# A change to a kernel

A Trainium2 kernel in raw Bass. Each change is traced through the code before it is run; then its result is given, and at the end why.

## The inputs

From the reference program:

~~~python
D_MODEL = 1024
BATCH = 1
SEQ = 512
DEPTH = 1
N_META = 16
D_MIX = 2 * D_MODEL
D_SSD = D_MIX // 2
SSD_HEAD_DIM = 64
SSD_HEADS = D_SSD // SSD_HEAD_DIM
SSD_GROUPS = 2
SSD_HEADS_PER_GROUP = SSD_HEADS // SSD_GROUPS
SSD_STATE = 128
SSD_CONV = 4
SSD_CHUNK = 256
D_XBC = D_SSD + 2 * SSD_GROUPS * SSD_STATE
D_S5 = D_MIX - D_SSD
S5_GROUP_WIDTH = 16
S5_GROUPS = D_S5 // S5_GROUP_WIDTH
S5_STATE = 64
D_FF = 4 * D_MODEL
D_IN_PROJ = D_SSD + D_XBC + SSD_HEADS + D_S5
NORM_EPS = 1e-5
DT_MIN = 0.001
DT_MAX = 0.1
_first_inputs = first_inputs
_narrow_inputs = first_inputs
DEPTH_2 = 2
CTX_LEN = 256
GRID_W = 64
CONV_DIM = 512
CONV_K = 31
NA_HEADS = 8
HEAD_DIM = 64
NA_DIM = NA_HEADS * HEAD_DIM
NA_KH_MAX = 8
NA_KW = 16
ROPE_THETA = 10000.0
FFN_DIM = 2816
FFN_CONV_K = 3
N_BRANCH = 2
EPS = 1e-6
GLU_END = 2 * CONV_DIM
QKV_END = GLU_END + 3 * NA_DIM
IN_DIM = QKV_END + N_BRANCH * D_MODEL
_drawn_inputs = setup_inputs
def setup_inputs(seed=0):
    out = dict(first_inputs(seed))
    for name, value in second_inputs(seed + 1).items():
        if name != "x":
            out[name + "_2"] = value
    return out
def setup_inputs(seed=0):
    import zlib
    import numpy as np
    out = dict(_drawn_inputs(seed))
    spreads = {}
    factors = {'lam_re': 6.675,
     'ctx_2': 2.748,
     'norm1_g_2': 8.0,
     'conv_dw_b_2': 8.0,
     'conv_ln_g_2': 8.0,
     'conv_ln_b_2': 8.0,
     'na_rpb_2': 8.0,
     'norm2_g_2': 6.392,
     'ffn_dw_b_2': 6.896,
     'final_norm_g_2': 2.837}
    for name, (base, spread) in spreads.items():
        noise = np.random.default_rng([zlib.crc32(name.encode()), seed]).standard_normal(out[name].shape)
        drawn = base * np.exp(spread * noise) if base else spread * noise
        out[name] = jnp.asarray(drawn.astype(out[name].dtype))
    for name, factor in factors.items():
        out[name] = (out[name] * factor).astype(out[name].dtype)
    return out
~~~

## The kernel

This version passes the check below. Parts that the changes do not touch are left out, as marked.

~~~python
import itertools
import math
import numpy as np
import concourse.bass as bass
import concourse.mybir as mybir
from concourse.alu_op_type import AluOpType as ALU
F32 = mybir.dt.float32
F32R = mybir.dt.float32r
ACT = mybir.ActivationFunctionType
AX = mybir.AxisListType
P = 128
DM = 1024
NT = DM // P
SEQ, N_META = 512, 16
TM = SEQ + N_META
HALF = TM // 2
SSD_HEADS, HEAD, STATE = 16, 64, 128
XBC_TILES = (DM + 4 * STATE) // P
CHUNK = 128
NCH = 5
# ... lines 21 to 41 left out
R = 4
CREDIT = 4
U_U, U_DT, U_XBC, U_Z = 0, 8, 9, 21
U_OUT1, U_GLU, U_OUT2, U_FF = 29, 37, 53, 61
# ... lines 46 to 69 left out
CONST = {"ident": 0, "ones": 128, "ones512": 256, "tri": 384, "rot": 512, "cos": 640, "sin": 1152, "keep": 1664}
NCONST = 1664 + NCH * CHUNK
class Steps:
    def __init__(self, sem, names, first=0):
        self.sem, self.names, self.n = sem, names, len(names)
# ... lines 75 to 81 left out
    def past(self, step, i=0, back=0):
        return (i + (self.first + CREDIT - back)) * self.n + self.names.index(step) + 1
def build(nc, A, out, ud, yd, pd):
# ... lines 85 to 98 left out
    O_H, O_HC, O_X = 48 * K, 64 * K, 72 * K
    res = at("res", [P, NT, SEQ], O_H)
    resc = at("resc", [P, NT, CTX], O_HC)
    XB = NT * TM * 4
    xhi = at("xhi", [P, NT, TM], O_X, F32R)
    x1 = at("x1", [P, NT, TM], O_X)
    xlo = at("xlo", [P, NT, TM], O_X + XB, F32R)
    O_HH = O_X + 2 * XB
    O_HL = O_HH + 16 * K
    hhi = at("hhi", [P, NT, SEQ], O_HH, F32R)
    h1 = at("h1", [P, NT, SEQ], O_HH)
    hlo = at("hlo", [P, NT, SEQ], O_HL, F32R)
# ... lines 111 to 121 left out
    SC = O_KC + 8 * K
    ps = nc.alloc_psum_tensor("ps", [P, 8, 512], F32)
    ident = cst[:, CONST["ident"]:CONST["ident"] + P]
    ones = cst[:, CONST["ones"]:CONST["ones"] + P]
# ... lines 126 to 133 left out
    def colr(name, n, k=0):
        return vec[:, VEC[name][0] + k:VEC[name][0] + k + n]
# ... lines 136 to 138 left out
    unit_done = [sem(f"unit_done{s}") for s in range(R)]
    acc_free = [sem(f"acc_free{s}") for s in range(R)]
# ... lines 141 to 144 left out
    def slot(g, i=0, rb=0):
        return g % R, g // R + i * rb
# ... lines 147 to 156 left out
    def loop(eng, n, body):
        if n == 1:
            body(0)
        else:
            with eng.Fori(0, n) as i:
                body(i)
# ... lines 163 to 166 left out
    def split_hi(act, g, i=0, rb=0):
        if g >= N_UNITS or whole(g):
            return
        s, rnd = slot(g, i, rb)
        act.wait_ge(landed[s], (raw_round(g, i, rb) + 1) * 16)
        act.wait_ge(unit_done[s], rnd + 1)
        act.activation(whi[:, s], wraw[:, s], ACT.Copy).then_inc(hi_done[s], 1)
# ... lines 174 to 176 left out
        s, rnd = slot(g, i, rb)
        pool.wait_ge(hi_done[s], split_round(g, i, rb) + 1)
        pool.tensor_tensor(wlo[:, s], wraw[:, s], whi[:, s].bitcast(F32), ALU.subtract).then_inc(lo_done[s], 1)
    def pool_units(pool, U, n, per=4):
# ... lines 181 to 184 left out
    def act_units(act, U, n, per=4):
# ... lines 186 to 199 left out
    def pe_unit(pe, g, i, rb, xh, xl, T, nk=8, dual=False, wide=False, c0=0, more=None):
        s, rnd = slot(g, i, rb)
        (here if whole(g) else hi_split)(pe, g, i, rb)
        pe.wait_ge(acc_free[s], rnd + 1)
        def product(w, x, kt, start, stop):
            parts = [(s + R * (kt // 4), 0, T)] if dual else parts_of(s, T, wide)
            for bank, a, b in parts:
                last = pe.matmul(ps[:, bank, 0:b - a], w[:, s, kt], x[:, kt, c0 + a:c0 + b], start=start, stop=stop)
            if more:
                last = second(pe, s, w, more[x is xl], kt, start, stop)
            return last
        if whole(g):
            for kt in range(nk):
                last = product(wraw, xh, kt, kt % 4 == 0 if dual else kt == 0, kt % 4 == 3 if dual else kt == nk - 1)
            last.then_inc(unit_done[s], 1)
            return
        for kt in range(nk):
            product(whi, xh, kt, kt % 4 == 0 if dual else kt == 0, False)
            product(whi, xl, kt, False, False)
        lo_split(pe, g, i, rb)
        for kt in range(nk):
            last = product(wlo, xh, kt, False, kt % 4 == 3 if dual else kt == nk - 1)
        last.then_inc(unit_done[s], 1)
    def second(pe, s, w, part, kt, start, stop):
        return pe.matmul(ps[:, R + s, 0:CTX], w[:, s, kt], part[:, kt], start=start, stop=stop)
    def pe_quad(pe, g, i, rb, xh, xl, T, nk=8, hi=None, lo=None, wide=False, c0=0, more=None, between=None, held=None):
        tail = nk - 2
        def product(j, w, x, kt, start=False, stop=False):
# ... lines 228 to 233 left out
        if whole(g):
            for kt in range(tail):
                if hi is not None:
                    hi(pe, kt)
                for j in range(R):
                    if kt == 0:
                        here(pe, g + j, i, rb)
                        pe.wait_ge(acc_free[slot(g + j, i, rb)[0]], slot(g + j, i, rb)[1] + 1)
# ... lines 242 to 244 left out
            for j in range(R):
# ... lines 246 to 249 left out
                last.then_inc(unit_done[slot(g + j, i, rb)[0]], 1)
            return
        for kt in range(tail):
            if hi is not None:
                hi(pe, kt)
            for j in range(R):
                if kt == 0:
                    hi_split(pe, g + j, i, rb)
                    pe.wait_ge(acc_free[slot(g + j, i, rb)[0]], slot(g + j, i, rb)[1] + 1)
                product(j, whi, xh, kt, start=kt == 0)
            if lo is not None:
                lo(pe, kt)
            for j in range(R):
                product(j, whi, xl, kt)
            if kt:
                for j in range(R):
# ... lines 266 to 271 stand in the diff
                if j == 0 and hi is not None:
                    hi(pe, kt)
                product(j, whi, xh, kt)
                product(j, wlo, xh, kt)
                if j == 0 and lo is not None:
                    lo(pe, kt)
                last = product(j, whi, xl, kt, stop=kt == nk - 1)
            if slot(g + j)[0] != held:
                last.then_inc(unit_done[slot(g + j, i, rb)[0]], 1)
    def read_out(g, i=0, rb=0, back=0):
        return slot(g, i, rb)[1] + 2 - back
# ... lines 283 to 285 left out
    NS = SC + 32 * K
    nsq = at("nsq", [P, 2, TM], NS)
    nacc = at("nacc", [P, TM], NS + 8 * TM)
    nrs = at("nrs", [P, TM], NS + 12 * TM)
    ntt = at("ntt", [P, 2, TM], NS + 16 * TM)
    nst = at("nst", [P, 2, 5], NS + 24 * TM)
    n_sq, n_acc, n_sum, n_root, n_rec, n_row, n_t, n_hi, n_lo, n_fin = (
        steps("norm_square", "sq"), steps("norm_squares_added", "acc"), steps("norm_sum", "sum"),
# ... lines 294 to 300 left out
    def norm_square(act, n, kt, src, T, ready):
        ready(act, kt)
        if kt >= 2 or n:
            act.wait_ge(n_acc.sem, n_acc.past("acc", squares(n) + kt - 2))
        act.activation(nsq[:, kt % 2, 0:T], src(kt), ACT.Square).then_inc(n_sq.sem, 1)
    def norm_add(dve, n, kt, T):
        a = nacc[:, 0:T]
        dve.wait_ge(n_sq.sem, n_sq.past("sq", squares(n) + kt))
        if kt == 0:
            if n:
                dve.wait_ge(n_sum.sem, n_sum.past("sum", n - 1))
            dve.tensor_copy(a, nsq[:, 0, 0:T]).then_inc(n_acc.sem, 1)
        else:
            dve.drain()
            dve.tensor_tensor(a, a, nsq[:, kt % 2, 0:T], ALU.add).then_inc(n_acc.sem, 1)
    def norm_act(act, n, T, eps, split=True, shift=None, dst=None, sums=6, one=False):
        norm_root_act(act, n, T, eps, sums)
        if T > 512:
            act.wait_ge(n_row.sem, n_row.past("row", n))
            act.activation(flat(nrs[:, 0:T], T), ps[:, 6:8, 0:HALF], ACT.Copy).then_inc(n_root.sem, 1)
        if split:
            for kt in range(NT):
                norm_hi_act(act, n, kt, T, shift, dst, one)
    def norm_root_act(act, n, T, eps, sums=6):
        act.wait_ge(n_sum.sem, n_sum.past("sum", n))
        tail = T % P
        if T > P:
            ins = act.activation(nst[:, 0, 0:T // P], ps[:, sums, 0:T // P], ACT.Sqrt, bias=col(eps))
        if tail:
# ... lines 330 to 338 stand in the diff
    def norm_sums_pe(pe, n, T, bank=6):
        pe.wait_ge(n_acc.sem, n_acc.past("acc", squares(n) + NT - 1))
        for j, w in token_tiles(T):
            last = pe.matmul(ps[0:w, bank, j:j + 1], nacc[:, j * P:j * P + w], ones[:, 0:1], start=True, stop=True)
        last.then_inc(n_sum.sem, 1)
    def norm_rows_pe(pe, n, T):
        pe.wait_ge(n_rec.sem, n_rec.past("rec", n))
        for j, w in token_tiles(T):
            for lo, hi in [(j * P, j * P + w)] if T <= 512 or j != 2 else [(256, 264), (264, 384)]:
                bank, at0 = (7, 0) if T <= 512 else (6, 0) if lo < HALF else (7, HALF)
                last = pe.matmul(ps[:, bank, lo - at0:hi - at0], nst[0:w, 1, j:j + 1].to_broadcast([w, P]),
                                 ident[0:w, lo - j * P:hi - j * P], start=True, stop=True)
        last.then_inc(n_row.sem, 1)
    def norm_dve(dve, n, src, T, gain, split=True, shift=None, dst=None, one=False):
        norm_rec_dve(dve, n, T)
        if split:
            norm_scale_dve(dve, n, src, T, gain, shift, dst, one)
        else:
            norm_in_place_dve(dve, n, src, T, gain)
    def norm_rec_dve(dve, n, T):
        dve.wait_ge(n_root.sem, n_root.past("root", n + (1 if n else 0)))
        tail = T % P
        if T > P:
            ins = dve.reciprocal(nst[:, 1, 0:T // P], nst[:, 0, 0:T // P])
        if tail:
            ins = dve.reciprocal(nst[0:tail, 1, T // P:T // P + 1], nst[0:tail, 0, T // P:T // P + 1])
        ins.then_inc(n_rec.sem, 1)
    def norm_row_dve(dve, n, T):
        if T > 512:
            dve.wait_ge(n_root.sem, n_root.past("root", 1))
            return nrs[:, 0:T]
        dve.wait_ge(n_row.sem, n_row.past("row", n))
        return ps[:, 7, 0:T]
    def norm_in_place_dve(dve, n, src, T, gain):
        r = norm_row_dve(dve, n, T)
        for kt in range(NT):
            dve.scalar_tensor_tensor(src(kt), src(kt), gain(kt), r, ALU.mult, ALU.mult).then_inc(n_fin.sem, 1)
        dve.drain()
    def norm_scale_dve(dve, n, src, T, gain, shift=None, dst=None, one=False, also=None):
# ... lines 378 to 381 left out
        def scaled(kt):
            dve.scalar_tensor_tensor(t(kt), src(kt), gain(kt), r, ALU.mult, ALU.mult).then_inc(n_t.sem, 1)
        scaled(0)
        for kt in range(NT):
# ... lines 386 to 388 left out
            dve.wait_ge(n_hi.sem, n_hi.past("hi", h0 + kt))
            if not one:
                b = shift(kt) if shift else 0.0
                dve.scalar_tensor_tensor(ylo[:, kt, 0:T], t(kt), b, yhi[:, kt, 0:T].bitcast(F32),
                                         ALU.add, ALU.subtract).then_inc(n_lo.sem, 1)
            if also:
                also(kt)
# ... lines 396 to 407 stand in the diff
    TB = O_KC
    xin = at("xin", [P, NT, TM], O_HH)
    cin = at("cin", [P, 2, 3 + TM + 1], O_HH)
    cac = at("cac", [P, 2, TM], O_HH + 8 * (TM + 4))
    zs = at("zs", [P, NT, SEQ], O_HL)
    xbc = at("xbc", [P, XBC_TILES, NCH * CHUNK], SC + 4 * NT * TM)
    ad = at("ad", [16, 2, NCH * CHUNK], TB)
# ... lines 415 to 430 left out
        pe_quad(pe, U_U, 0, 0, xhi, xlo, TM, wide=True, **normed("mix"))
        loop_u(U_U + R, 1, TM)
        pe_unit(pe, U_DT, 0, 0, xhi, xlo, TM, wide=True)
        loop_u(U_XBC, 3, TM)
        loop_u(U_Z, 2, SEQ, N_META)
    def proj_act(act):
        for m in range(NT):
            s, rnd = slot(U_U + m)
            act.wait_ge(unit_done[s], rnd + 2)
            if m >= 2:
                act.wait_ge(s_uw[m % 2], 16 * (m // 2))
            act.activation(uk[:, m % 2].rearrange("p k (a c) -> p a c k", a=2),
                           ps[:, 2 * s:2 * s + 2, 0:HALF].rearrange("p a (c k) -> p a c k", k=LB), ACT.Copy).then_inc(acc_free[s], 1)
            split_hi(act, U_U + m + R)
            act.wait_ge(acc_free[s], read_out(U_U + m))
            act.dma_start(ud[m], uk[:, m % 2].rearrange("p k c -> p (k c)")).then_inc(s_uw[m % 2], 16)
        s, rnd = slot(U_DT)
        act.wait_ge(unit_done[s], rnd + 2)
# ... lines 449 to 456 left out
        def silu(m):
            act.wait_ge(s_conv.sem, s_conv.past("conv", m))
            act.activation(xbc[:, m, FRONT:], cac[:, m % 2], ACT.Silu).then_inc(s_xbc.sem, 1)
        for m in range(XBC_TILES):
            s, rnd = slot(U_XBC + m)
            act.wait_ge(unit_done[s], rnd + 2)
# ... lines 463 to 574 left out
    d_min, d_yv, d_xe, d_cb, d_wm, d_sv = (steps("ssd_clamped", "min"), steps("ssd_y_read", "yv"), steps("ssd_x_to_end", "xe"),
# ... lines 576 to 578 left out
    d_ce, d_gp, d_gd, d_sq = (steps("ssd_c_scaled", "ce"), steps("ssd_gated", "g"), steps("ssd_last_gated", "g"),
                              steps("ssd_squares", "sq"))
    d_ph, d_pp = sem("s5_phases_kept"), sem("s5_last_phases_kept")
    def chunk(c):
        return slice(c * CHUNK, (c + 1) * CHUNK)
# ... lines 584 to 618 left out
    def ssd_y_pe(pe, c, g):
        i = 2 * (c - 1) + g
        pe.wait_ge(d_wm.sem, d_wm.past("wm", i))
# ... lines 622 to 631 left out
        pe.wait_ge(d_bt.sem, d_bt.past("bt", c))
        for g in range(2):
            last = pe.matmul(ps[:, g], btok[:, g], xe[:, group(g)].rearrange("p a b -> p (a b)"), start=True, stop=True)
        last.then_inc(d_st.sem, 1)
# ... lines 636 to 642 stand in the diff
        ssd_prologue_pe(pe)
        ssd_turn_pe(pe, 0)
        for c in range(1, NCH):
# ... lines 646 to 666 left out
            if c < NCH - 1:
                ssd_state_pe(pe, c)
            ada(9, 12)
# ... lines 670 to 683 stand in the diff
        act.wait_ge(d_ce.sem, d_ce.past("ce", 2 * (c - 1) + q // 2, 2))
        act.activation(eb[:, heads_of(q)], ps[:, 4 + q % 2].rearrange("p (h l) -> p h l", h=4), ACT.Exp).then_inc(d_eb.sem, 1)
    def ssd_decay_act(act, c, g):
# ... lines 687 to 690 left out
    def ssd_keep_act(act, c):
# ... lines 692 to 694 left out
        act.activation(btok[:, :], ps[:, 2, 0:256].rearrange("p (a b) -> p a b", a=2), ACT.Copy).then_inc(d_bt.sem, 1)
    def ssd_state_act(act, c):
        act.wait_ge(d_sv.sem, d_sv.past("sv", c - 1))
        act.wait_ge(d_y.sem, d_y.past("y", 2 * (c - 1) - 1))
        for h in range(16):
            last = act.activation(st[:, (c + 1) % 2, h], st[:, c % 2, h], ACT.Copy, scale=dca[:, c, h:h + 1])
        last.then_inc(d_sd.sem, 1)
    def ssd_square_act(act, c):
# ... lines 703 to 709 stand in the diff
        act.activation(dte[:, :], dte[:, :], ACT.Exp)
        act.activation(dca[:, :], ps[:, 3, 256:256 + 16 * NCH].rearrange("p (c h) -> p c h", c=NCH), ACT.Exp).then_inc(d_exps.sem, 1)
        ssd_keep_act(act, 0)
        for c in range(1, NCH):
# ... lines 714 to 719 left out
            if c < NCH - 1:
                ssd_keep_act(act, c)
                ssd_state_act(act, c)
            if c > 1:
# ... lines 724 to 729 stand in the diff
            pool.wait_ge(d_yv.sem, d_yv.past("yv", 2 * (c - 1) + 1))
            y = Y[:, :, chunk(c - 1)]
            pool.tensor_tensor(y, y, zs[:, :, chunk(c - 1)], ALU.mult).then_inc(d_gp.sem, 1)
        all_freed(pool, U_OUT1)
        for c in range(1, NCH):
# ... lines 735 to 758 left out
        last = dve.tensor_tensor(xdt[:, :], ps[:, 0:2].rearrange("p a (h d) -> p (a h) d", d=HEAD),
                                 adt[:, c, 1].unsqueeze(2).to_broadcast([P, 16, HEAD]), ALU.mult)
# ... lines 761 to 779 left out
    def ssd_dve(dve):
# ... lines 781 to 789 left out
        for c in range(1, NCH):
# ... lines 791 to 803 left out
            for g in range(2):
                dve.wait_ge(d_w.sem, d_w.past("w", 2 * (c - 1) + g))
                w = wd[:, c % 2, group(g)]
                dve.tensor_tensor(w, w, cbm[:, g].unsqueeze(1).to_broadcast([P, 8, CHUNK]), ALU.mult).then_inc(d_wm.sem, 1)
            if c < NCH - 1:
                ssd_state_dve(dve, c)
        c = NCH - 1
        all_freed(dve, U_OUT1)
        for g in range(2):
# ... lines 813 to 828 stand in the diff
        else:
            ins = dve.scalar_tensor_tensor(d, ps[:, s, 0:T], gate(m), d, ALU.mult, ALU.add)
        if other:
            d = other[0][:, m]
            ins = dve.scalar_tensor_tensor(d, ps[:, R + s, 0:CTX], other[1](m), d, ALU.mult, ALU.add)
        ins.then_inc(acc_free[s], 1)
    def add_dve(dve, U, n, dst, T, gate=None, other=None):
        loop(dve, n, lambda i: [add_unit_dve(dve, U + j, i, 1, i * 4 + j, dst, T, gate, other) for j in range(4)])
        dve.drain()
    def add_norm_dve(dve, U, n, dst, T, gate=None):
        for m in range(NT):
            add_unit_dve(dve, U + m, 0, 0, m, dst, T, gate)
            if m:
                norm_add(dve, n, m - 1, T)
        norm_add(dve, n, NT - 1, T)
    def add_norm_act(act, U, n, src, T):
        added = lambda e, kt: e.wait_ge(acc_free[(U + kt) % R], read_out(U + kt))
        for m in range(NT):
            split_hi(act, U + m + R)
            if m:
                norm_square(act, n, m - 1, src, T, added)
        norm_square(act, n, NT - 1, src, T, added)
# ... lines 851 to 924 left out
        act.activation(m8, q(X1), ACT.Exp, scale=8.0).then_inc(e_pa.sem, 1)
# ... lines 926 to 953 left out
    def s5_powers_dve(dve):
# ... lines 955 to 971 left out
        for k in range(3):
            src = (q(CN), q(SN)) if k == 0 else (q(E8), q(E8 + 1))
# ... lines 974 to 1001 left out
        ins = eng.tensor_copy(ej[:, :, pr, LB * LB], e2[:, :, LB, pr])
# ... lines 1003 to 1014 left out
            sp.wait_ge(f_l.sem, f_l.past("lo", i - 2))
# ... lines 1016 to 1075 left out
        dve.wait_ge(f_h.sem, f_h.past("hi", i))
# ... lines 1077 to 1120 left out
        pe.wait_ge(f_v.sem, f_v.past("sp", i))
# ... lines 1122 to 1166 left out
    def s5_head_act(act, i):
        act.wait_ge(f_hd.sem, f_hd.past("bat", i))
        act.activation(bat[:, :], ps[:, 0:2].rearrange("p r (q m) -> p r q m", q=4), ACT.Copy).then_inc(f_a.sem, 1)
# ... lines 1170 to 1181 left out
    def s5_hi(act, i):
        act.wait_ge(s_yr[i % 2], 16 * (i // 2 + 1))
        act.activation(hhi[:, i], yf[:, i % 2], ACT.Copy).then_inc(f_h.sem, 1)
# ... lines 1185 to 1212 left out
    s5o = at("s5o", [P, NT, SEQ], SC)
    def glu_act(act):
        act.wait_ge(f_l.sem, f_l.past("lo", NT - 1))
        n = NORM["s5"]
        out_done = lambda e, kt: e.wait_ge(acc_free[(U_GLU + 2 * kt) % R], read_out(U_GLU + 2 * kt))
        src = lambda kt: s5o[:, kt]
        for m in range(NT):
            g = U_GLU + 2 * m
            split_hi(act, g + R)
            s, rnd = slot(g + 1)
            act.wait_ge(unit_done[s], rnd + 2)
            act.wait_ge(acc_free[g % R], read_out(g, 0, 0, 1))
# ... lines 1225 to 1233 stand in the diff
            dve.wait_ge(unit_done[s], rnd + 2)
            dve.wait_ge(acc_free[(g + 1) % R], read_out(g + 1))
            ins = dve.scalar_tensor_tensor(s5o[:, m].rearrange("p (c k) -> p k c", k=LB), ps[:, s, :].rearrange("p (k c) -> p k c", k=LB),
# ... lines 1237 to 1266 stand in the diff
                s, rnd = slot(U_FF + m, c, 4)
                act.wait_ge(unit_done[s], rnd + 2)
                act.wait_ge(m_v.sem, m_v.past("v", c * 8 + m, 2))
                ins = act.activation(rl[:, m % 2], ps[:, s, :], ACT.Relu)
                ins.then_inc(acc_free[s], 1)
                split_hi(act, U_FF + m + R, c, 4)
                act.wait_ge(m_v.sem, m_v.past("v", c * 8 + m))
                act.activation(hhi[:, m], rv[:, m % 2], ACT.Copy).then_inc(m_h.sem, 1)
                if c is LAST:
                    norm_square(act, first, m, context.src, CTX, lambda e, kt: e.wait_ge(s_c, 16))
            if c is not LAST:
                for m in range(8):
                    split_hi(act, U_FF + 8 + m + R, c, 4)
        loop(act, LAST, chunk)
        chunk(LAST)
        norm_root_act(act, first, CTX, "eps6")
        for m in range(R):
            split_hi(act, N_B1 - 8 + m + R)
        for kt in range(NT):
            norm_hi_act(act, first, kt, CTX, context.modv(0), one=True)
        for m in range(NT):
            norm_square(act, NORM["final1"], m, lambda kt: res[:, kt], SEQ,
                        lambda e, kt: e.wait_ge(acc_free[(N_B1 - 8 + kt) % R], read_out(N_B1 - 8 + kt)))
# ... lines 1290 to 1298 stand in the diff
                dve.tensor_tensor(hlo[:, m], rv[:, m % 2], hhi[:, m].bitcast(F32), ALU.subtract).then_inc(m_l.sem, 1)
                if m % 2:
                    dve.drain()
                if c is LAST:
                    norm_add(dve, first, m, CTX)
            if c is not LAST:
                for m in range(8):
                    add_unit_dve(dve, U_FF + 8 + m, c, 4, m, res, SEQ)
                dve.drain()
# ... lines 1308 to 1312 left out
        norm_scale_dve(dve, first, context.src, CTX, context.gain(0), context.modv(0), one=True)
# ... lines 1314 to 1355 left out
    class Pass:
# ... lines 1357 to 1388 left out
        def src(self, kt):
            return self.res[:, kt, 0:self.T]
# ... lines 1391 to 1415 left out
        for kt in range(NT):
# ... lines 1417 to 1433 left out
        for kt in range(NT):
# ... lines 1435 to 1456 left out
        s, rnd = slot(g)
# ... lines 1458 to 1466 left out
        for kt in range(NT):
# ... lines 1468 to 1470 left out
        for kt in range(NT):
# ... lines 1472 to 1479 left out
        pe.wait_ge(p.x_v.sem, p.x_v.past("done", i, 1))
# ... lines 1481 to 1488 left out
            pe.wait_ge(p.x_v.sem, p.x_v.past("done", 3 * h + 1))
# ... lines 1490 to 1522 left out
            pe.wait_ge(p.x_v.sem, p.x_v.past("done", 3 * hp + 2 if p.lat else hp))
            if hp and p.one:
                pe.wait_ge(p.o_a.sem, p.o_a.past("hi", hp - 1))
            elif hp:
                pe.wait_ge(p.o_v.sem, p.o_v.past("lo", hp - 1))
# ... lines 1528 to 1538 left out
    def mix_pe(pe, p):
        xh = whole_of(p, xhi)
# ... lines 1541 to 1574 left out
            pe.wait_ge(p.o_a.sem, p.o_a.past("hi", 3))
        else:
            pe.wait_ge(p.o_v.sem, p.o_v.past("lo", 3))
# ... lines 1578 to 1581 left out
        s, rnd = slot(g)
# ... lines 1583 to 1591 left out
                act.wait_ge(p.x_v.sem, p.x_v.past("done", 3 * h - 1 if p.lat else h - 1))
# ... lines 1593 to 1596 left out
                act.wait_ge(p.x_v.sem, p.x_v.past("done", 3 * (h - 1) + i))
# ... lines 1598 to 1616 left out
    def out_hi_act(act, p, hp):
        src, o = ps[:, 2, 0:p.T], whole_of(p, hhi)[:, 4 + hp, 0:p.T]
# ... lines 1619 to 1624 left out
        T = p.T
# ... lines 1626 to 1722 left out
    def out_lo_dve(dve, p, hp):
        src, o, h = ps[:, 2, 0:p.T], hlo[:, 4 + hp, 0:p.T], hhi[:, 4 + hp, 0:p.T].bitcast(F32)
        dve.wait_ge(p.o_a.sem, p.o_a.past("hi", hp))
        if p.lat:
            o, h, src = grid(o), grid(h), bycol(src)
# ... lines 1728 to 1735 left out
        T, l = p.T, p.l
# ... lines 1737 to 1793 left out
            dve.wait_ge(p.c_h.sem, p.c_h.past("hi", m))
# ... lines 1795 to 1809 left out
        T, l = p.T, p.l
# ... lines 1811 to 1832 left out
        def product(g, w, x, kt, start=False, stop=False):
# ... lines 1834 to 1856 left out
        for kt in range(4):
            pe.wait_ge(p.c_h.sem, p.c_h.past("hi", kt))
# ... lines 1859 to 1867 left out
            pe.wait_ge(p.c_lo.sem, p.c_lo.past("lo", kt))
# ... lines 1869 to 1889 left out
        T = p.T
# ... lines 1891 to 1907 left out
                dve.wait_ge(p.m_h.sem, p.m_h.past("hi", m))
# ... lines 1909 to 1915 left out
        U = p.U + 52
# ... lines 1917 to 1919 left out
    def ffn_pe(pe, p, q):
        for U, D, t0, n in ffn_units(p):
# ... lines 1922 to 1929 left out
            ready = dict(hi=lambda pe, kt: pe.wait_ge(p.f_h.sem, p.f_h.past("hi", t0 + kt)),
                         lo=lambda pe, kt: pe.wait_ge(p.f_v.sem, p.f_v.past("lo", t0 + kt)))
# ... lines 1932 to 1943 left out
        for kt in range(NT):
# ... lines 1945 to 1948 left out
    def out_latent_pe(pe, p, q):
        pe_quad(pe, p.U + 44, 0, 0, mhi, mlo, p.T, hi=lambda pe, kt: pe.wait_ge(p.m_h.sem, p.m_h.past("hi", kt)),
                lo=lambda pe, kt: pe.wait_ge(p.m_v.sem, p.m_v.past("lo", kt)))
# ... lines 1952 to 1956 left out
        U = p.U + 52
# ... lines 1958 to 1962 left out
    def out_latent_act(act, p, q):
        for kt in range(NT):
# ... lines 1965 to 1968 left out
        for kt in range(NT):
            norm_hi_act(act, q.norm(1), kt, q.T, q.modv(3), (xchi, xclo))
        added = lambda e, kt: e.wait_ge(acc_free[(p.U + 44 + kt) % R], read_out(p.U + 44 + kt))
# ... lines 1972 to 1977 left out
        for kt in range(NT):
# ... lines 1979 to 1989 left out
    def ffn_act(act, p, q):
        T, l = p.T, p.l
        W = T + CTX if q else T
        f, gated, h = (f2, g2, h2hi) if q else (fa, fs[:, :, 1], hhi)
        for U, D, t0, n in ffn_units(p):
            def body(i):
                for j in range(2):
                    t = i * 2 + (t0 + j)
                    for k, name in enumerate("ag"):
# ... lines 1999 to 2001 left out
                        ins = act.activation(f[:, j, k, 0:T], ps[:, s, 0:T], ACT.Identity,
                                             scale=col(f"fw1{l}", t + 22 * k), bias=col(f"fb{l}", t + 22 * k))
                        if q:
                            ins = act.activation(f[:, j, k, T:W], ps[:, R + s, 0:CTX], ACT.Identity,
                                                 scale=col(f"fw1{l}", t + 22 * k), bias=col(f"fb{l}", t + 22 * k))
# ... lines 2007 to 2017 left out
    def ffn_dve(dve, p, q):
        T, l = p.T, p.l
        W = T + CTX if q else T
        f, gated, h, hl = (f2, g2, h2hi, h2lo) if q else (fa, fs[:, :, 1], hhi, hlo)
        for U, D, t0, n in ffn_units(p):
            def body(i):
                for j in range(2):
# ... lines 2025 to 2039 left out
                    dve.wait_ge(p.f_h.sem, p.f_h.past("hi", t))
                    m = i * 2 + j
                    dve.tensor_tensor(hl[:, m, 0:W], gated[:, j, 0:W], h[:, m, 0:W].bitcast(F32), ALU.subtract).then_inc(p.f_v.sem, 1)
# ... lines 2043 to 2052 left out
    SUMS = {"c0b": lambda e, kt: e.wait_ge(acc_free[(N_B1 + N_WHOLE - 8 + kt) % R], read_out(N_B1 + N_WHOLE - 8 + kt)),
            "c1a": lambda e, kt: e.wait_ge(acc_free[(U_KV - 8 + kt) % R], read_out(U_KV - 8 + kt)),
            "l1a": lambda e, kt: e.wait_ge(acc_free[(U_KV - 8 + kt) % R], read_out(U_KV - 8 + kt))}
# ... lines 2056 to 2058 left out
        for kt in range(NT):
# ... lines 2060 to 2068 left out
        norm_scale_dve(dve, n, then.src, then.T, then.gain(0), then.modv(0), also=lambda kt: add(R + kt // 2) if kt % 2 else None)
    def norm_all(eng, p, k):
# ... lines 2071 to 2073 left out
        def act_part(act):
            if name in SUMS:
                for kt in range(NT):
                    norm_square(act, n, kt, p.src, p.T, SUMS[name])
            norm_act(act, n, p.T, "eps6", True, shift, dst=(xkhi, xklo) if p.key == "c1" else None)
        def dve_part(dve):
            if name in SUMS:
                for kt in range(NT):
# ... lines 2082 to 2089 stand in the diff
            for s in every_steps:
                s.credit(pool)
            for s in range(R):
                pool.nop().then_inc(unit_done[s], 1)
                pool.nop().then_inc(acc_free[s], 1)
    with nc.Block() as block:
        @block.sync
        def _(sp):
            sp.dma_start(pm[:, 0:3], A["s5_lam"]).then_inc(s_5in, 16)
            for h in range(4):
                sp.dma_start(xin[:, 2 * h:2 * h + 2], A["x0T"][:, 2 * h:2 * h + 2]).then_inc(s_in[h], 16)
            def load(g, row, i=0, rb=0):
                s = g % R
                if whole(g - R):
                    sp.wait_ge(unit_done[s], slot(g, i, rb)[1] + 1)
                elif g >= R:
                    sp.wait_ge(lo_done[s], freed_round(g, i, rb))
                sp.dma_start(wraw[:, s], A["stream"][row]).then_inc(landed[s], 16)
# ... lines 2108 to 2113 left out
            sp.dma_start(bin5[:, :], A["s5_bc"][:, 0:2]).then_inc(s_5b, 16)
            sp.dma_start(cst[:, 256:], A["consts"][:, 256:]).then_inc(s_more, 16)
            segment(R, R, U_OUT1 - R)
            sp.wait_ge(e_pv.sem, e_pv.past("kept"))
            sp.wait_ge(e_pa.sem, e_pa.past("mag"))
            sp.dma_start(pd, kept[:, :]).then_inc(s_kept, 16)
            segment(U_OUT1, U_OUT1, R)
            def load_ada(u):
                s, rnd = ada_slot(u)
                sp.wait_ge(lo_done[s], rnd)
                sp.dma_start(wraw[:, s], A["w_ada"][u]).then_inc(landed[s], 16)
            for u in range(ADA_SSD):
# ... lines 2126 to 2133 stand in the diff
            for i in range(2):
                s5_load(sp, i)
            segment(U_OUT1 + R, U_OUT1 + R, U_ADA - U_OUT1 - R)
            for u in range(ADA_SSD, ADA_SSD + ADA_HEAD):
                load_ada(u)
            for i in range(NT):
                a = ADA_SSD + ADA_HEAD + 8 * i
# ... lines 2141 to 2156 left out
            sp.wait_ge(n_fin.sem, n_fin.past("fin", 2 * NT - 1))
            sp.dma_start(out, res[:, :]).then_inc(s_out, 16)
            sp.wait_ge(s_out, 16)
        @block.tensor
        def _(pe):
            pe.wait_ge(s_cst, 32)
# ... lines 2163 to 2177 stand in the diff
                    norm_all("pe", p, 0)(pe)
                    kv_pe(pe, p, passes[3])
                    continue
                mix_pe(pe, p)
                merge_pe(pe, p)
                if p.one:
                    pe_quad(pe, p.U + 44, 0, 0, m1, mlo, p.T, hi=lambda pe, kt: pe.wait_ge(p.m_w.sem, p.m_w.past("w", kt)))
                    norm_rows_pe(pe, passes[1].norm(0), SEQ)
# ... lines 2186 to 2190 left out
                else:
                    add_pe(pe, p.U + 44, 2, mhi, mlo, p.T, hi=lambda pe, kt: pe.wait_ge(p.m_h.sem, p.m_h.past("hi", kt)),
                           lo=lambda pe, kt: pe.wait_ge(p.m_v.sem, p.m_v.past("lo", kt)))
# ... lines 2194 to 2197 left out
        def _(act):
# ... lines 2199 to 2201 left out
            for kt in range(NT):
                norm_square(act, NORM["mix"], kt, lambda kt: xin[:, kt], TM, lambda e, kt: e.wait_ge(s_in[kt // 2], 16))
            for g in range(R):
                split_hi(act, g)
            act.wait_ge(s_cst, 32)
            norm_act(act, NORM["mix"], TM, "eps5")
            s5_sin_act(act)
            act.activation(cs[:, :], colr("c", 16).rearrange("p (k c) -> p k c", c=2), ACT.Silu).then_inc(s_cs, 1)
# ... lines 2210 to 2222 stand in the diff
                    norm_all("act", p, 0)(act)
                    kv_act(act, p, passes[3])
                    continue
# ... lines 2226 to 2236 left out
            norm_act(act, NORM["final2"], SEQ, "eps6", split=False)
        @block.vector
        def _(dve):
            s5_param_dve(dve)
            for kt in range(NT):
                norm_add(dve, NORM["mix"], kt, TM)
            dve.wait_ge(s_cst, 32)
# ... lines 2244 to 2266 stand in the diff
                    norm_all("dve", p, 0)(dve)
                    kv_dve(dve, p, passes[3])
                    continue
# ... lines 2270 to 2418 left out
    for m, (lo, hi) in MIX.items():
# ... lines 2420 to 2460 left out
~~~

## The check

Each version is built for the chip and then run in the instruction-level simulator with its race detector on. The run must end, and the outputs must be finite and agree with the reference within bounds. A version can fail by a data race, a semaphore race, a deadlock, NaN or inf, wrong values, a read of memory that it has not written, or a refusal by the build. The simulator fills memory that was never written with NaN and refuses most reads of bytes that still belong to an earlier tile. The race detector takes semaphore waits and drains, with what follows from them, as order. Queue order serves between TensorE's matmuls and transposes, except in the row-tile case below; on another engine it does not order a compute instruction's write after an earlier compute instruction's read, whatever the distance. It also counts as data races, when nothing orders them, two engines on one PSUM bank and 32-partition quadrant, reads included; two matmuls from different row tiles of one tiling mode into one bank and quadrant; and two Pool instructions in which different Q7 cores both read or both write the same 16 partitions, the cores being counted from each operand's start partition. A wait on an engine's compute instruction covers its earlier compute instructions. Most reads of SBUF or PSUM bytes last written under another tensor's name are refused, padding included.

## Change 1, to the kernel above

~~~diff
--- before.py
+++ after.py
@@ -266,6 +266,8 @@
                     if kt == 1:
                         lo_split(pe, g + j, i, rb)
                     product(j, wlo, xh, kt - 1)
+        if between:
+            between()
         for j in range(R):
             product(j, wlo, xh, tail - 1)
             for kt in range(tail, nk):
@@ -330,9 +332,19 @@
             ins = act.activation(nst[0:tail, 0, T // P:T // P + 1], ps[0:tail, 6, T // P:T // P + 1], ACT.Sqrt, bias=col(eps)[0:tail])
         ins.then_inc(n_root.sem, 1)
     def norm_hi_act(act, n, kt, T, shift=None, dst=None, one=False):
-        act.wait_ge(n_t.sem, n_t.past("t", hi_before[n] + kt))
+        act.wait_ge(n_t.sem, n_t.past("t", t_before[n] + kt))
         b = shift(kt) if shift else 0.0
         act.activation((x1 if one else (dst or (xhi, xlo))[0])[:, kt, 0:T], ntt[:, kt % 2, 0:T], ACT.Identity, bias=b).then_inc(n_hi.sem, 1)
+    def raw_hi_act(act, n, kt, src, g, dst):
+        act.activation(dst[:, kt, 0:SEQ], src(kt), ACT.Copy, scale=g(kt)).then_inc(n_hi.sem, 1)
+    def raw_row_dve(dve, n):
+        r = norm_row_dve(dve, n, SEQ)
+        dve.tensor_copy(nrs[:, 0:SEQ], r)
+        dve.drain()
+        return nrs[:, 0:SEQ]
+    def raw_lo_dve(dve, n, kt, src, g, hi, lo):
+        dve.wait_ge(n_hi.sem, n_hi.past("hi", hi_before[n] + kt))
+        dve.scalar_tensor_tensor(lo[:, kt, 0:SEQ], src(kt), g(kt), hi[:, kt, 0:SEQ].bitcast(F32), ALU.mult, ALU.subtract).then_inc(n_lo.sem, 1)
     def norm_pe(pe, n, T):
         norm_sums_pe(pe, n, T)
         norm_rows_pe(pe, n, T)
@@ -396,12 +408,17 @@
         dve.drain()
     NORM = {"mix": 0, "ssd": 1, "s5": 2, "mlp": 3, "c0a": 4, "final1": 5, "l0a": 6, "c0b": 7, "l0b": 8,
             "c1a": 9, "l1a": 10, "l1b": 11, "final2": 12}
-    hi_before, lo_before, done, kept_lo = [], [], 0, 0
+    RAW = ("ssd", "s5", "mlp")
+    hi_before, lo_before, t_before, done, kept_lo, scaled_done = [], [], [], 0, 0, 0
     for name in NORM:
+        t_before.append(scaled_done)
+        scaled_done += 0 if "final" in name or name in RAW else NT
         hi_before.append(done)
         lo_before.append(kept_lo)
         done += 0 if "final" in name else NT
         kept_lo += 0 if "final" in name or name == "c0a" else NT
+    g1 = lambda name: (lambda kt: colr(name, 1, kt))
+    rsrc = lambda kt: res[:, kt]
     def normed(name):
         return dict(hi=lambda pe, kt: pe.wait_ge(n_hi.sem, n_hi.past("hi", hi_before[NORM[name]] + kt)),
                     lo=lambda pe, kt: pe.wait_ge(n_lo.sem, n_lo.past("lo", lo_before[NORM[name]] + kt)))
@@ -636,7 +653,7 @@
     def ssd_sums_pe(pe, c):
         pe.wait_ge(d_sq.sem, d_sq.past("sq", c - 1))
         for kt in range(NT):
-            last = pe.matmul(ps[:, 0, c - 1:c], xbc[:, kt, chunk(c)], ones[:, 0:1], start=kt == 0, stop=kt == NT - 1)
+            last = pe.matmul(ps[:, 4, c - 1:c], xbc[:, kt, chunk(c)], ones[:, 0:1], start=kt == 0, stop=kt == NT - 1)
         if c == NCH - 1:
             last.then_inc(n_sum.sem, 1)
     def ssd_pe(pe):
@@ -670,14 +687,9 @@
             if c == 1:
                 pe.wait_ge(d_exps.sem, d_exps.past("exps"))
                 pe.wait_ge(s_ar, 1)
-        pe.wait_ge(d_wm.sem, d_wm.past("wm", 2 * (NCH - 2)))
-        for c in (1, 2):
-            ssd_sums_pe(pe, c)
         for g in range(2):
             ssd_y_pe(pe, NCH - 1, g)
         ada_turn(pe, 2)
-        for c in (NCH - 2, NCH - 1):
-            ssd_sums_pe(pe, c)
     def ssd_grow_act(act, c, q):
         i = 4 * (c - 1) + q
         act.wait_ge(d_min.sem, d_min.past("min", i))
@@ -703,7 +715,7 @@
         if c < NCH - 1:
             act.wait_ge(d_gp.sem, d_gp.past("g", c - 1))
         else:
-            act.wait_ge(d_gd.sem, d_gd.past("g"))
+            act.wait_ge(d_gd.sem, d_gd.past("g", 1))
         act.activation(xbc[:, 0:NT, chunk(c)], Y[:, :, chunk(c - 1)], ACT.Square).then_inc(d_sq.sem, 1)
     def ssd_act(act):
         act.wait_ge(d_scal.sem, d_scal.past("scal"))
@@ -724,6 +736,9 @@
                 ada_rows(act, c - 2)
                 ssd_square_act(act, c - 1)
         ada_cols(act, 2)
+        for kt in range(NT):
+            act.wait_ge(d_gd.sem, d_gd.past("g", 1))
+            raw_hi_act(act, NORM["ssd"], kt, ysrc, g1("g_ssd"), hhi)
         ssd_square_act(act, NCH - 1)
     def ssd_pool(pool):
         def gate(c):
@@ -813,16 +828,20 @@
             ssd_y_dve(dve, c, g)
             dve.drain()
             y = Y[:, 4 * g:4 * g + 4, chunk(c - 1)]
-            ins = dve.tensor_tensor(y, y, zs[:, 4 * g:4 * g + 4, chunk(c - 1)], ALU.mult)
-        ins.then_inc(d_gd.sem, 1)
-        dve.drain()
+            dve.tensor_tensor(y, y, zs[:, 4 * g:4 * g + 4, chunk(c - 1)], ALU.mult).then_inc(d_gd.sem, 1)
+        dve.drain()
+        for kt in range(NT):
+            raw_lo_dve(dve, NORM["ssd"], kt, ysrc, g1("g_ssd"), hhi, hlo)
     ysrc = lambda kt: Y[:, kt]
     def add_pe(pe, U, n, xh, xl, T, nk=8, hi=None, lo=None, more=None):
         pe_quad(pe, U, 0, 0, xh, xl, T, nk, hi=hi, lo=lo, more=more)
         loop(pe, n - 1, lambda i: [pe_unit(pe, U + R + j, i, 1, xh, xl, T, nk, more=more) for j in range(4)])
-    def add_unit_dve(dve, g, i, rb, m, dst, T, gate=None, other=None):
+    def add_unit_dve(dve, g, i, rb, m, dst, T, gate=None, other=None, r=None):
         s, rnd = slot(g, i, rb)
         dve.wait_ge(unit_done[s], rnd + 2)
+        if r is not None:
+            dve.tensor_tensor(ps[:, s, 0:T], ps[:, s, 0:T], r, ALU.mult)
+            dve.drain()
         d = dst[:, m, 0:T]
         if gate is None:
             ins = dve.tensor_tensor(d, d, ps[:, s, 0:T], ALU.add)
@@ -1225,9 +1244,15 @@
             act.activation(sgl[:, m % 2], ps[:, s, :], ACT.Sigmoid, bias=col("b_glu", m + 8)).then_inc(acc_free[s], 1)
             split_hi(act, g + 1 + R)
             if m:
+                out_done(act, m - 1)
+                raw_hi_act(act, n, m - 1, src, g1("g_s5"), xhi)
                 norm_square(act, n, m - 1, src, SEQ, out_done)
+        out_done(act, NT - 1)
+        raw_hi_act(act, n, NT - 1, src, g1("g_s5"), xhi)
         norm_square(act, n, NT - 1, src, SEQ, out_done)
+        norm_root_act(act, n, SEQ, "eps5")
     def glu_dve(dve):
+        n, src = NORM["s5"], lambda kt: s5o[:, kt]
         for m in range(NT):
             g = U_GLU + 2 * m
             s, rnd = slot(g)
@@ -1237,30 +1262,71 @@
                                            col("b_glu", m), sgl[:, m % 2].rearrange("p (k c) -> p k c", k=LB), ALU.add, ALU.mult)
             ins.then_inc(acc_free[s], 1)
             if m:
-                norm_add(dve, NORM["s5"], m - 1, SEQ)
-        norm_add(dve, NORM["s5"], NT - 1, SEQ)
+                raw_lo_dve(dve, n, m - 1, src, g1("g_s5"), xhi, xlo)
+                norm_add(dve, n, m - 1, SEQ)
+        dve.drain()
+        raw_lo_dve(dve, n, NT - 1, src, g1("g_s5"), xhi, xlo)
+        norm_add(dve, n, NT - 1, SEQ)
+        norm_rec_dve(dve, n, SEQ)
+    def out2_act(act):
+        n = NORM["mlp"]
+        added = lambda e, kt: e.wait_ge(acc_free[(U_OUT2 + kt) % R], read_out(U_OUT2 + kt))
+        for m in range(NT):
+            split_hi(act, U_OUT2 + m + R)
+            if m:
+                norm_square(act, n, m - 1, rsrc, SEQ, added)
+        s, rnd = slot(U_OUT2 + NT - 1)
+        act.wait_ge(unit_done[s], rnd + 2)
+        for kt in range(NT):
+            added(act, kt)
+            raw_hi_act(act, n, kt, rsrc, g1("g_mlp"), xhi)
+        norm_square(act, n, NT - 1, rsrc, SEQ, added)
+        norm_root_act(act, n, SEQ, "eps5")
+    def out2_dve(dve):
+        n = NORM["mlp"]
+        r = raw_row_dve(dve, NORM["s5"])
+        for m in range(NT):
+            add_unit_dve(dve, U_OUT2 + m, 0, 0, m, res, SEQ, r=r)
+            if m:
+                norm_add(dve, n, m - 1, SEQ)
+        dve.drain()
+        for kt in range(NT):
+            raw_lo_dve(dve, n, kt, rsrc, g1("g_mlp"), xhi, xlo)
+        norm_add(dve, n, NT - 1, SEQ)
+        norm_rec_dve(dve, n, SEQ)
+    def raw_pe(pe, U, n, xh, xl, sums):
+        pe_quad(pe, U, 0, 0, xh, xl, SEQ, between=sums, **normed(n))
+        norm_rows_pe(pe, NORM[n], SEQ)
+        for j in range(R):
+            pe_unit(pe, U + R + j, 0, 0, xh, xl, SEQ)
+    def raw_sums_ssd(pe):
+        for c in range(1, NCH):
+            ssd_sums_pe(pe, c)
     rl = at("rl", [P, 2, SEQ], SC)
     LAST = 3
     m_v, m_h, m_l = steps("mlp_square", "v"), steps("mlp_hi", "hi"), steps("mlp_lo", "lo")
     rv = at("rv", [P, 2, SEQ], SC + 4 * K)
     def mlp_pe(pe):
-        def chunk(c):
-            pe_quad(pe, U_FF, c, 4, xhi, xlo, SEQ, **normed("mlp"))
+        n = NORM["mlp"]
+        def chunk(c, b, last=False):
+            pe_quad(pe, U_FF + 16 * b, c, 4, xhi, xlo, SEQ, between=None if b else lambda: norm_sums_pe(pe, n, SEQ), **normed("mlp"))
+            if not b:
+                norm_rows_pe(pe, n, SEQ)
             for j in range(4):
-                pe_unit(pe, U_FF + 4 + j, c, 4, xhi, xlo, SEQ)
-            if c is LAST:
+                pe_unit(pe, U_FF + 16 * b + 4 + j, c, 4, xhi, xlo, SEQ)
+            if last:
                 norm_sums_pe(pe, NORM["c0a"], CTX)
-            pe_quad(pe, U_FF + 8, c, 4, hhi, hlo, SEQ, hi=lambda pe, kt: pe.wait_ge(m_h.sem, m_h.past("hi", c * 8 + kt)),
-                    lo=lambda pe, kt: pe.wait_ge(m_l.sem, m_l.past("lo", c * 8 + kt)))
-            if c is LAST:
+            pe_quad(pe, U_FF + 16 * b + 8, c, 4, hhi, hlo, SEQ, hi=lambda pe, kt: pe.wait_ge(m_h.sem, m_h.past("hi", c * 8 + (8 * b + kt))),
+                    lo=lambda pe, kt: pe.wait_ge(m_l.sem, m_l.past("lo", c * 8 + (8 * b + kt))))
+            if last:
                 norm_rows_pe(pe, NORM["c0a"], CTX)
             for j in range(4):
-                pe_unit(pe, U_FF + 12 + j, c, 4, hhi, hlo, SEQ)
-        loop(pe, LAST, chunk)
-        chunk(LAST)
+                pe_unit(pe, U_FF + 16 * b + 12 + j, c, 4, hhi, hlo, SEQ)
+        chunk(0, 0)
+        loop(pe, LAST - 1, lambda i: chunk(i, 1))
+        chunk(0, LAST, True)
     def mlp_act(act, context):
         act.dma_start(resc[:, :], A["ctxT"]).then_inc(s_c, 16)
-        act.wait_ge(n_hi.sem, n_hi.past("hi", hi_before[NORM["mlp"]] + NT - 1))
         first = NORM["c0a"]
         def chunk(c):
             for m in range(8):
@@ -1290,9 +1356,12 @@
         norm_root_act(act, NORM["final1"], SEQ, "eps5")
     def mlp_dve(dve, context):
         first = NORM["c0a"]
+        r = raw_row_dve(dve, NORM["mlp"])
         def chunk(c):
             for m in range(8):
                 dve.wait_ge(acc_free[(U_FF + m) % R], read_out(U_FF + m, c, 4))
+                dve.tensor_tensor(rl[:, m % 2], rl[:, m % 2], r, ALU.mult)
+                dve.drain()
                 dve.wait_ge(m_h.sem, m_h.past("hi", c * 8 + m, 2))
                 dve.tensor_tensor(rv[:, m % 2], rl[:, m % 2], rl[:, m % 2], ALU.mult).then_inc(m_v.sem, 1)
                 dve.wait_ge(m_h.sem, m_h.past("hi", c * 8 + m))
@@ -2082,8 +2151,6 @@
                     norm_add(dve, n, kt, p.T)
             norm_dve(dve, n, p.src, p.T, p.gain(k), True, shift, dst=(xkhi, xklo) if p.key == "c1" else None)
         return {"act": act_part, "pe": lambda pe: norm_pe(pe, n, p.T), "dve": dve_part}[eng]
-    g1 = lambda name: (lambda kt: colr(name, 1, kt))
-    rsrc = lambda kt: res[:, kt]
     with nc.Block() as setup:
         @setup.gpsimd
         def _(pool):
@@ -2126,8 +2193,10 @@
                 load_ada(u)
             sp.wait_ge(s_kept, 16)
             sp.wait_ge(n_lo.sem, n_lo.past("lo", 2 * NT - 1))
+            sp.wait_ge(d_sq.sem, d_sq.past("sq", NCH - 2))
             sp.dma_start(ks[:, :], pd).then_inc(s_back, 16)
             sp.dma_start(cc5[:, :], A["s5_bc"][:, 2:4]).then_inc(s_5c, 16)
+            sp.wait_ge(n_sum.sem, n_sum.past("sum", NORM["ssd"]))
             sp.dma_start(d5[:, :], A["s5_d"]).then_inc(s_5c, 16)
             for b in range(2):
                 sp.wait_ge(s_uw[b], 16 * (NT // 2))
@@ -2163,15 +2232,12 @@
             norm_pe(pe, NORM["mix"], TM)
             proj_pe(pe)
             ssd_pe(pe)
-            norm_rows_pe(pe, NORM["ssd"], SEQ)
-            add_pe(pe, U_OUT1, 2, hhi, hlo, SEQ, **normed("ssd"))
+            raw_pe(pe, U_OUT1, "ssd", hhi, hlo, lambda: raw_sums_ssd(pe))
             s5_pe(pe)
             pe.wait_ge(f_r.sem, f_r.past("ada", NT - 1))
             add_pe(pe, U_GLU, 4, hhi, hlo, SEQ, hi=lambda pe, kt: pe.wait_ge(f_h.sem, f_h.past("hi", kt)),
                    lo=lambda pe, kt: pe.wait_ge(f_l.sem, f_l.past("lo", kt)))
-            norm_pe(pe, NORM["s5"], SEQ)
-            add_pe(pe, U_OUT2, 2, xhi, xlo, SEQ, **normed("s5"))
-            norm_pe(pe, NORM["mlp"], SEQ)
+            raw_pe(pe, U_OUT2, "s5", xhi, xlo, lambda: norm_sums_pe(pe, NORM["s5"], SEQ))
             mlp_pe(pe)
             for p in passes:
                 if p.key == "c1":
@@ -2210,13 +2276,11 @@
             proj_act(act)
             ssd_act(act)
             act.dma_start(res[:, :], A["x0T"][:, :, N_META:]).then_inc(s_x, 16)
-            norm_act(act, NORM["ssd"], SEQ, "eps5", dst=(hhi, hlo), sums=0)
+            norm_root_act(act, NORM["ssd"], SEQ, "eps5", 4)
             act_units(act, U_OUT1, 2)
             s5_act(act)
             glu_act(act)
-            norm_act(act, NORM["s5"], SEQ, "eps5")
-            add_norm_act(act, U_OUT2, NORM["mlp"], rsrc, SEQ)
-            norm_act(act, NORM["mlp"], SEQ, "eps5")
+            out2_act(act)
             mlp_act(act, passes[0])
             for p in passes:
                 if p.key == "c1":
@@ -2244,23 +2308,22 @@
             norm_dve(dve, NORM["mix"], lambda kt: xin[:, kt], TM, g1("g_mix"))
             proj_dve(dve)
             ssd_dve(dve)
-            norm_dve(dve, NORM["ssd"], ysrc, SEQ, g1("g_ssd"), dst=(hhi, hlo))
             dve.wait_ge(s_x, 16)
             s5_begin_dve(dve)
+            norm_rec_dve(dve, NORM["ssd"], SEQ)
+            r = raw_row_dve(dve, NORM["ssd"])
             for m in range(R):
-                add_unit_dve(dve, U_OUT1 + m, 0, 0, m, res, SEQ)
+                add_unit_dve(dve, U_OUT1 + m, 0, 0, m, res, SEQ, r=r)
             dve.wait_ge(s_back, 16)
             dve.wait_ge(s_5c, 32)
             s5_tables(dve, 0)
             for m in range(R, NT):
-                add_unit_dve(dve, U_OUT1 + m, 0, 0, m, res, SEQ)
+                add_unit_dve(dve, U_OUT1 + m, 0, 0, m, res, SEQ, r=r)
             dve.drain()
             s5_dve(dve)
             ada_dve(dve)
             glu_dve(dve)
-            norm_dve(dve, NORM["s5"], lambda kt: s5o[:, kt], SEQ, g1("g_s5"))
-            add_norm_dve(dve, U_OUT2, NORM["mlp"], res, SEQ)
-            norm_dve(dve, NORM["mlp"], rsrc, SEQ, g1("g_mlp"))
+            out2_dve(dve)
             mlp_dve(dve, passes[0])
             for p in passes:
                 if p.key == "c1":
~~~

### Trace

1. Hunks in order.
   - `pe_quad` calls `between()` before its tail.
   - `norm_hi_act` counts from `t_before`. New `raw_hi_act`, `raw_row_dve` and `raw_lo_dve` touch `n_hi`, `n_lo` and `nrs`.
   - `RAW` and `t_before` are added to the index tables.
   - SSD sums move to bank 4 and into the OUT1 quad. `d_gd` counts two increments. Raw hi/lo go to `hhi`/`hlo`.
   - `add_unit_dve` may multiply PSUM by `r` in place.
   - GLU writes `xhi`/`xlo` early. `out2_act`, `out2_dve` and `raw_pe` are new.
   - The MLP's chunk 0 is peeled on PE, and `rl` is multiplied by `r`.
   - SP gains waits on `d_sq` and `n_sum`.
   - The three norm calls in the main blocks are replaced.

2. Arithmetic. Norm is x·g·r with r per token, and a projection over features lets r be applied afterwards. OUT1 and OUT2 compute `ps * r` and then add to `res`. The MLP computes relu(z)·r and squares it, right because r > 0. Token order: `s5o` is stored through "p (c k) -> p k c", and the sums run on its natural order, so r is in `res` order.

3. Indices. Does any counter slip? `n_hi`: each RAW norm still increments 8 times, so `hi_before` is 0, 8, 16, 24, 32 for mix, ssd, s5, mlp, c0a. `n_t`: only scaled norms increment; `t_before` is 0 for mix, 8 for each of the three RAW norms and 8 for c0a, matching the 8 real increments. `n_lo`: ssd covers 8..15, so SP's `past("lo", 2 * NT - 1)` is the last of ssd. `n_root`: mix gives two, the others one each, matching `n + 1`. `n_sum`, `n_rec` and `n_row` advance once per norm; for mlp `if not b` keeps rows to the peeled chunk. The counters agree.

4. SSD gate. `dve.tensor_tensor(y, y, ...).then_inc(d_gd.sem, 1)` now fires for g = 0 and g = 1, and both ACT waits ask for `past("g", 1)`, the second. Are the Pool-gated chunks 0 to 2 of `Y` visible to ACT? `ssd_square_act` for c = 1, 2, 3 waited `d_gp.past("g", c - 1)`, that is 0, 1, 2, before the raw loop. DVE's `raw_lo_dve` reads the same chunks after `n_hi`, which follows those waits.

5. `hlo` and `zs` share O_HL. DVE writes `hlo` after its own gate reads `zs`: `dve.drain()` stands between. Pool's reads of `zs` precede `d_gp`, which ACT saw before incrementing `n_hi`. `hhi` lies over `cin` and `cac`; ACT writes it after the last `ssd_y_dve`, so the SSD's PE and DVE work up to the last y is behind it.

6. Bank 4. The previous user is the decay exponent, `ps[:, 4 + q % 2]`, read by ACT in `ssd_grow_act`. The sums run in `between`, after the quad's `n_hi` waits for kt 0 to 5, and ACT issued every such read before raw hi. Columns 0..3 are separate groups run one after another, so a start in a later column cannot hurt a finished one, by the Trainium skill's PSUM page on the zero region. The quad accumulates in banks 0 to 3 and is not disturbed. `norm_root_act(..., 4)` reads `ps[:, 4, 0:4]` after `n_sum`, incremented on c = 4.

7. Deferred sums read `xbc[:, 0:8, chunk]`, later than before. Who may overwrite these bytes? `xbc` begins at SC + 16896 with 2560 bytes a tile; tiles 0..7 end at SC + 37376. SP loads `ks` and `cc5` after `n_lo` and the last `d_sq`, and `d5` and later loads after `n_sum`. `s5_begin_dve` now runs on DVE before `norm_rec_dve`, hence possibly before the sums finish; its body and the addresses of `ks` and `cc5` are left out, so nothing printed shows an overlap.

8. `nrs` is at SC + 32768 + 6336 = SC + 39104 to SC + 41216, under `xbc` tiles 8 and 9 (B). `raw_row_dve` writes it after `n_row`, which PE increments after all SSD matmuls. Does r survive `s5_tables(dve, 0)` until units 4..7? The tables' places are left out; the printed names at SC (`s5o`, `rl`, `rv`) end by SC + 16 K, clear of it.

9. Deadlock in OUT1. PE: quad with sums, then rows wait `n_rec`. ACT: after the last square `norm_root_act` waits `n_sum`, then `act_units`. DVE: `s_x`, `s5_begin_dve`, `norm_rec_dve`, row, adds. SP stops at `n_sum` before loading U_OUT1 + R, but the quad needs only the four units already loaded by `segment(U_OUT1, U_OUT1, R)`. `s_x` is issued before ACT's root. The chain moves.

10. Deadlock in GLU/OUT2. For m = 1 ACT waits `out_done(0)`, writes hi(0), square(0); DVE does glu(1), then `raw_lo_dve(0)`. ACT's sigmoid of m = 1 precedes `out_done(0)`, so glu(1) can go. By m = 7 `split_hi(g + 1 + R)` has split U_OUT2..+3, so the quad runs while ACT waits in `norm_root_act` for s5. For mlp, splits m = 4..7 are U_FF..+3, again enough for the quad holding the sums.

11. Overwriting `xhi`. In `out2_act` ACT waits `unit_done` of U_OUT2 + 7 before raw hi, so PE has finished reading `xhi`/`xlo`. DVE passed the same wait in `add_unit_dve` before writing `xlo`. In GLU, hi(0) follows `acc_free` from DVE's glu, after `s5_dve` and `ada_dve`. Whether `sgl` lies inside `xhi`/`xlo` is not printed.

12. DVE hazards. In `add_unit_dve` the in-place PSUM product is followed by a drain and then read; only one PSUM input, since r was copied to `nrs`. `raw_lo_dve(m - 1)` reads `s5o` after `n_hi`, which follows `acc_free` of its writer. Rewriting `nrs` for s5 and mlp: earlier reads are followed by drains. The mlp `rl` product is drained before the square, and ACT reuses `rl` after `m_v` two back. Closed.

13. MLP loop. `chunk(i, 1)` for i = 0, 1 uses U_FF + 16 and `c * 8 + (8 + kt)`: chunks 1 and 2; `chunk(0, 3, True)` gives units U_FF + 48 and index 24 + kt, matching ACT and DVE's c = 3. `slot` gives the same round: (g + 16)//4 = g//4 + 4.

14. Banks 6 and 7 for s5, mlp, c0a: each sum waits for `n_acc`, behind the previous root; each row waits for `n_rec`, which DVE issues after copying the earlier row out. c0a's norms do not write `nrs`, so r lasts the whole MLP.

15. Forecast: no printed line breaks. The riskiest access is the late read of `xbc` by the sums, closed on SP by the new `n_sum` wait; the residual doubt is an unseen S5 buffer on `xbc`, `nrs` or `xhi`. A pass is expected, with a data race the next candidate.

Verdict before the run: it passes the check (chance of passing: 70 in 100).

### Result

The version passed the check.

## Why change 1 passed

A near version failed with a data race:

~~~text
RaceCondition: Single-core race (core 0)
READ(xbc_76) without proper synchronization with prior op WRITE(d5_122) that updates s5_c_landed to 32, but this READ only waited on s5_c_landed >= 0. The prior op is SDMA packets on HWDGE queue of SP (qSPDynamicHW) engines 0,1,2,3,4,5,6,7,8,9,10,11,12,13,14,15 (#79 on engine 0).
Prior Instruction I-422 :  SP DMACopy out=[dt.float32@d5_122_set:[[64, 16], [1, 64]]] in=[dt.float32@s5_d_set:[[64, 16], [1, 64]]] queue=qSPDynamicHW mode=Copy oob_is_err=True cce_op=AluOpType.bypass single_packet=False ant_dge_precooked=True  update:S[s5_c_landed]+=16
[cut]
~~~

From that version to this one:

~~~diff
--- before.py
+++ after.py
@@ -2197,8 +2197,8 @@
             sp.dma_start(ks[:, :], pd).then_inc(s_back, 16)
             sp.dma_start(cc5[:, :], A["s5_bc"][:, 2:4]).then_inc(s_5c, 16)
+            sp.wait_ge(n_sum.sem, n_sum.past("sum", NORM["ssd"]))
             sp.dma_start(d5[:, :], A["s5_d"]).then_inc(s_5c, 16)
             for b in range(2):
                 sp.wait_ge(s_uw[b], 16 * (NT // 2))
-            sp.wait_ge(n_sum.sem, n_sum.past("sum", NORM["ssd"]))
             for i in range(2):
                 s5_load(sp, i)
~~~

The weak place is the move of the four SSD sums into `raw_sums_ssd`, run by `between` inside the OUT1 quad. They still read `xbc[:, kt, chunk(c)]`, now later, while SP is already loading S5 data. SP's earlier waits, on `n_lo` and on `d_sq.past("sq", NCH - 2)`, only show that the raw halves and the squares have been written; they do not show that TensorE has read the squares.

The line that holds is `sp.wait_ge(n_sum.sem, n_sum.past("sum", NORM["ssd"]))`, placed before the DMA into `d5`. `ssd_sums_pe` increments `n_sum` on its matmul for `c == NCH - 1`, and a wait on that covers the earlier sums.

In the near version this wait stood after the `d5` load and the `s_uw` waits. The message names exactly that: `READ(xbc_76)` unordered with `WRITE(d5_122)`, the SP DMACopy I-422. The reading instruction is cut off; likely it is a sum matmul. The rule, from the check and the message, is that a DMA into bytes that another engine has still to read needs a semaphore path from the reader to the issuing queue. Code and message together show the shared bytes, since the address of `d5` is not printed. On a chip the load could replace squares before they are summed; not run.

The trace in hindsight. The forecast was right. Step 7 decided it: it placed tiles 0..7 at SC + 16896 to SC + 37376 and noted that `d5` and later loads come after `n_sum`. Step 15 named this late read as the riskiest access.

Step 7 on `ks`, `cc5` and `s5_begin_dve`, step 8 on the tables' places and step 11 on `sgl` rested on left-out lines. The pass settles these for the simulator: with `cc5` and `ks` loaded before `n_sum`, no race was reported. Step 6 did not follow the left-out ada work for bank 4; the pass covers that as well.

To carry over. When reads of a buffer are moved later, as these sums were, check each DMA that reuses its bytes for a wait on the last moved reader; a wait on the buffer's writer does not protect it.
